# A change to a kernel

A Trainium2 kernel in raw Bass. Each change is traced through the code before it is run; then its result is given, and at the end why.

## The inputs

From the reference program:

~~~python
D_MODEL = 1024
BATCH = 1
SEQ = 512
DEPTH = 1
GRID_W = 64
PLE_DIM = 256
ATT_HEADS = 8
ATT_KV_HEADS = 2
HEAD_DIM = 128
Q_BLOCK = 128
ROPE_THETA = 10000.0
DN_HEADS = 8
DN_DK = 128
DN_DV = 128
CONV_K = 5
CHUNK = 64
EPS = 1e-6
ATT_W = ATT_HEADS * HEAD_DIM
KV_W = ATT_KV_HEADS * HEAD_DIM
DN_KW = DN_HEADS * DN_DK
DN_VW = DN_HEADS * DN_DV
IN_SIZES = (ATT_W, KV_W, KV_W, ATT_W,
            DN_KW, DN_KW, DN_VW, 2 * DN_HEADS, 2 * DN_HEADS, DN_VW,
            D_MODEL, D_MODEL)
IN_W = ATT_W + 2 * KV_W + ATT_W + 2 * DN_KW + DN_VW + 4 * DN_HEADS + DN_VW + 2 * D_MODEL
CTX_LEN = 256
GLA_HEADS = 4
GLA_DK = 64
GLA_DV = 128
GLA_WIDTH = GLA_HEADS * GLA_DV
GATE_RANK = 16
GATE_NORMALIZER = 16.0
POOL_WINDOWS = (2, 4, 8, 16)
POOL_GROUP = 128
POOL_WIDTH = POOL_GROUP * len(POOL_WINDOWS)
MIX_WIDTH = GLA_WIDTH + POOL_WIDTH
Q_COLS = GLA_HEADS * GLA_DK
K_COLS = GLA_HEADS * GLA_DK
V_COLS = GLA_WIDTH
G_COLS = GLA_WIDTH
A_COLS = 2 * GATE_RANK
OFF_K = Q_COLS
def setup_inputs(seed=0):
    out = dict(first_inputs(seed))
    for name, value in second_inputs(seed + 1).items():
        if name != "x":
            out[name + "_2"] = value
    return out
def setup_inputs(seed=0):
    import zlib
    import numpy as np
    out = dict(_drawn_inputs(seed))
    spreads = {}
    factors = {'q_norm': 7.639,
     'k_norm': 8.0,
     'ple_norm': 3.0,
     'norm1_g_2': 3.633,
     'b_decay_2': 3.991,
     'gla_norm_g_2': 23.201,
     'pool_scale_2': 15.747,
     'dn_norm': 5.037,
     'norm_post': 3.817,
     'norm2_g_2': 8.0}
    for name, (base, spread) in spreads.items():
        noise = np.random.default_rng([zlib.crc32(name.encode()), seed]).standard_normal(out[name].shape)
        drawn = base * np.exp(spread * noise) if base else spread * noise
        out[name] = __import__('jax').numpy.asarray(drawn.astype(out[name].dtype))
    for name, factor in factors.items():
        out[name] = (out[name] * factor).astype(out[name].dtype)
    return out
~~~

## The kernel

This version passes the check below. Parts that the changes do not touch are left out, as marked.

~~~python
import itertools
from contextlib import ExitStack
import numpy as np
import concourse.bass as bass
from concourse import mybir
F32 = mybir.dt.float32
U32 = mybir.dt.uint32
I32 = mybir.dt.int32
ALU = mybir.AluOpType
ACT = mybir.ActivationFunctionType
AXX = mybir.AxisListType.X
P = 128
SEQ, DM = 512, 1024
NT = SEQ // P
KC = DM // P
# ... lines 16 to 20 left out
CONV_K = 5
# ... lines 22 to 29 left out
NE, NG, EPG, DE = 32, 4, 8, 256
# ... lines 31 to 38 left out
WC = 256
# ... lines 40 to 179 left out
class Lane:
# ... lines 181 to 183 left out
        self.i, self.per, self.at = None, {}, None
    def value(self, table, sem):
        n = table[sem]
        if self.i is None or not self.per.get((id(table), sem), 0):
            return n
        return self.i * self.per[(id(table), sem)] + n
    def did(self, ins, sem=None, also=()):
        sem = self.chain if sem is None else sem
        ins.then_inc(sem, 1)
        self.raised[sem] = self.raised.get(sem, 0) + 1
        self.eng.wait_ge(sem, self.value(self.raised, sem))
        for s in also:
            self.raise_(s)
    def go(self, ins, sem=None):
        sem = self.chain if sem is None else sem
        ins.then_inc(sem, 1)
        self.raised[sem] = self.raised.get(sem, 0) + 1
    def raise_(self, sem, n=1):
        self.raised[sem] = self.raised.get(sem, 0) + n
        self.eng.sem_inc(sem, n)
    def need(self, sem, n=1):
        self.followed[sem] = self.followed.get(sem, 0) + n
        self.eng.wait_ge(sem, self.value(self.followed, sem))
    def enter(self, i, raised, followed):
        self.i = i
        self.per = {}
        for s, n in raised.items():
            self.raised.setdefault(s, 0)
            self.per[(id(self.raised), s)] = n
        for s, n in followed.items():
            self.followed.setdefault(s, 0)
            self.per[(id(self.followed), s)] = n
        self.at = (dict(self.raised), dict(self.followed))
    def done(self):
        self.i, self.per = None, {}
    def leave(self, turns):
        for table, before in ((self.raised, self.at[0]), (self.followed, self.at[1])):
            for s in table:
                per = self.per.get((id(table), s), 0)
                assert table[s] - before.get(s, 0) == per, (s, table[s] - before.get(s, 0), per)
                table[s] = before.get(s, 0) + turns * per
        self.i, self.per = None, {}
def build(nc, a, out, dumps):
    ctx = ExitStack()
    with ctx:
        def sb(name, *shape):
            return ctx.enter_context(nc.sbuf_tensor(name, [P, *shape], F32))
        def sem(name):
            return ctx.enter_context(nc.semaphore(name))
        const = sb("const", C_N)
        ident = const[:, C_ID:C_ID + P]
        ones = const[:, C_ONE:C_ONE + P]
        tri = [const[:, C_TA:C_TA + P], const[:, C_TB:C_TB + P]]
        same = const[:, C_SAME:C_SAME + P]
        tri64 = [const[:, C_TC + g * CK:C_TC + (g + 1) * CK] for g in range(2)]
        diag32 = const[:, C_DG:C_DG + CK]
        kept_both = ctx.enter_context(nc.sbuf_tensor("kept", [P, 2, P], I32))
        kept = [kept_both[:, d, :] for d in range(2)]
        sums_of = [const[:, C_SUMS + d * GSUM:C_SUMS + (d + 1) * GSUM] for d in range(2)]
        rest_of = [const[:, C_BGT:C_BGT + P], const[:, C_LT:C_LT + P]]
        eps = const[:, C_EPS:C_EPS + 1]
        eps128 = const[:, C_EPS + 1:C_EPS + 2]
        one = const[:, C_EPS + 2:C_EPS + 3]
        spare = const[:, C_EPS + 3:C_EPS + 4]
        fold = const[:, C_SEL:C_SEL + 32]
# ... lines 249 to 256 stand in the diff
        dn_sum = small[:, 64:128].rearrange("p (n q) -> p n q", q=NT)
        dn_inv = small[:, 128:192].rearrange("p (a q h) -> p a q h", a=2, q=NT)
        qk_sum = ss[:, 16:56].rearrange("p (t h) -> p t h", h=10)
# ... lines 260 to 268 stand in the diff
        gsp = sb("gsp", 2, KC)
        gtrow = sb("gtrow", DM)
        extra = sb("extra", 3 * DM)
        ARENA = 44100
        arena = sb("arena", ARENA)
        top = [0]
        def at(off, *shape):
            n = int(np.prod(shape))
            assert off + n <= ARENA, (off, n)
            top[0] = off + n
            v = arena[:, off:off + n]
            if len(shape) == 1:
                return v
            names = "abcde"[:len(shape)]
            return v.rearrange(f"p ({' '.join(names)}) -> p {' '.join(names)}",
                               **{k: s for k, s in zip(names[1:], shape[1:])})
        K = 256
        hT = at(0, KC, SEQ)
        mixT = at(16 * K, KC, SEQ)
        B = 32 * K
        xr = at(B, KC, SEQ)
        xsq = at(B + 16 * K, KC, SEQ)
        xp = at(16 * K, KC, SEQ)
        oT = at(B, KC, SEQ)
        atok = at(B + 16 * K, NT, 1536)
        qkT = at(B + 40 * K, 10, SEQ)
        rt = at(B + 60 * K, 2, 10, HD // 2)
        rope = at(top[0], NT, 2, HD // 2)
        azs = at(B + 106 * K, KC, SEQ)
        dbp = at(top[0], SEQ)
        assert top[0] <= ARENA - 2 * KC * WC
        qkn = at(B + 67 * K, 2, HD)
        pb = at(top[0], 4, SEQ)
        pbs = [pb[:, n] for n in range(4)] + [arena[:, B + 64 * K:B + 64 * K + SEQ]]
        turn_q, turn_k = at(top[0], 4, NT, HD // 2), at(top[0], 4, NT, HD // 2)
        top[0] = B + 76 * K
        pT = at(top[0], 2, NT, SEQ)
        tmpA = at(top[0], 2, SEQ)
        top[0] += 2 * P
        sqA = at(top[0], 10, HD)
        jA = at(top[0], DM)
        assert top[0] <= B + 106 * K, top[0] / K
        HALF_T = SEQ // 2
        part_q = [at(B + 106 * K + 4 * n * K, 4, WC) for n in range(3)]
        held_q = [at(B + 84 * K + n * SEQ, 2, HALF_T) for n in range(4)]
        term_q = [at(B + 4 * n * K, 4, HALF_T) for n in range(4)]
        gates = at(B + 16 * K, KC, SEQ)
        part_a = [at(B + 40 * K + 2 * n * SEQ, 4, WC) for n in range(3)]
        held_a = [at(B + 40 * K + (6 + n) * SEQ, 2, HALF_T) for n in range(4)]
        term_h = [at(B + 60 * K, 4, HALF_T), at(B + 97 * K, 4, HALF_T), at(B + 102 * K, 4, HALF_T),
                  at(B + 92 * K, 4, HALF_T)]
        term_o = [at(B + 32 * K, 4, HALF_T), at(B + 36 * K, 4, HALF_T), oT[:, 0:4, HALF_T:SEQ],
                  at(B + 68 * K, 4, HALF_T)]
        qT = at(B, NH, SEQ)
        kT = at(B + 16 * K, NH, SEQ)
        ktok = at(B + 32 * K, NT, NH, HD)
        vtok = at(B + 48 * K, NT, NH, HD)
        oacc = at(B + 64 * K, NT, NH, HD)
        state = at(B + 80 * K, 2, NH, HD)
        gbuf = at(top[0], 4, NT, 16)
        co = at(top[0], 8, 64)
        co_g, co_G, co_eG, co_b, co_ce, co_kc = [co[:, k, :] for k in range(6)]
        co_v = gbuf[:, 1, :, :].rearrange("p q n -> p (q n)")
        D = top[0]
# ... lines 333 to 335 left out
        top[0] = D + 16 * K
# ... lines 337 to 353 left out
        assert top[0] <= 32 * K
# ... lines 355 to 358 left out
        assert top[0] <= D + 16 * K
# ... lines 360 to 365 left out
        term_n = [at(B + 64 * K, 4, HALF_T), at(B + 68 * K, 4, HALF_T), onT[:, 0:4, HALF_T:SEQ],
                  at(B + 72 * K, 4, HALF_T)]
        held_w = held_b[0:2] + [at(B + 96 * K + n * SEQ, 2, HALF_T) for n in range(2)]
        term_w = [at(4 * n * K, 4, HALF_T) for n in range(4)]
        term_g = [at(B + (16 + 4 * n) * K, 4, HALF_T) for n in range(4)]
        mo = at(B + 16 * K, NT, DM)
        x1 = at(B + 32 * K, NT, DM)
        x1T = at(0, KC, SEQ)
        pinT = at(B + 48 * K, 2, SEQ)
        sg = at(B + 64 * K, NT, DM)
        et = at(B, NT, DM)
        hcT = at(16 * K, KC, CTX)
        ctxt = at(B + 56 * K, NTC, DM)
        rowv = at(B + 80 * K, DM)
        rowv2 = at(top[0], DM)
        tmpB = at(top[0], 2, SEQ)
        junk = at(top[0], DM)
        xn = at(B + 16 * K, NT, DM)
        h2T = at(0, KC, SEQ)
        q2T = at(B, 2, SEQ)
        k2T = at(B + 4 * K, 2, SEQ)
        g2T = at(B + 8 * K, H2, SEQ)
        catT = at(B + 16 * K, KC, SEQ)
        k2 = at(B + 48 * K, NT + NTC, 256)
        v2 = at(top[0], NT + NTC, 512)
        p2 = at(top[0], NT, 512)
        a2T = at(top[0], SEQ + CTX)
        wdec = at(top[0], 512)
        bdec = at(top[0], 512)
        wpool = at(top[0], len(WINDOWS), P)
        la_at = top[0] = top[0] + DM
        la = at(top[0], NT + NTC, 512)
        G = top[0]
        pm = at(G, 2, NT, SEQ)
        top[0] = G + 2048
        kst_at = top[0]
        kst = at(top[0], NT + NTC, 512)
        sq4 = at(top[0], H2, SEQ)
        top[0] -= H2 * SEQ
        eb = at(top[0], 2, SEQ)
        enb = at(top[0], 2, SEQ)
        dec2 = at(top[0], 2, 2, NT + NTC, 2)
        swork = at(top[0], 2, 2, 2, P)
        qb = at(0, 2, 2, SEQ)
        kb = at(8 * K, 2, 2, SEQ)
        sprev = at(16 * K, 2, 2, 8, P)
        wo23 = [extra[:, 0:KC * WC].rearrange("p (c n) -> p c n", n=WC), at(24 * K, KC, WC)]
        scm01, scm23 = at(G, 4, SEQ), at(B + 66 * K, 4, SEQ)
        scm = [scm01[:, n] for n in range(4)] + [scm23[:, n] for n in range(4)]
        term_c = [at(B + (16 + 4 * n) * K, 4, HALF_T) for n in range(4)]
        part_c = [at(147 * K, 4, WC), at(151 * K, 4, WC), at(115 * K, 4, WC)]
        held_c = [at(119 * K + n * SEQ, 2, HALF_T) for n in range(4)]
        held_d = [at(16 * K + n * SEQ, 2, HALF_T) for n in range(4)]
        pms = [pm[:, 0], pm[:, 1], pm[:, 0], at(16 * K, NT, SEQ)]
        pmTs = at(24 * K, 4, SEQ)
        STATES = (4, 5, 0, 3, 1, 2)
        wa2 = at(155 * K, KC, 32)
        q2tok = at(24 * K, NT, WC)
        zab = at(24 * K, 4, 512)
        rr = at(8 * K, SEQ)
        zabs = [at(28 * K, 4, 512)[:, n] for n in range(4)] + [gtrow[:, n * 512:(n + 1) * 512] for n in range(2)]
        x3 = x1
        x3n = at(B, NT, DM)
        h3T = h2T
# ... lines 430 to 438 stand in the diff
        rcol = at(top[0], 8, NT)
        rplace = at(top[0], NT, 2, NE)
        rthr = at(top[0], ROUNDS - 1)
        rpast = at(top[0], 2 * NT, ROUNDS - 1)
        rround = at(top[0], 2 * NT, ROUNDS)
# ... lines 444 to 451 stand in the diff
        sil = at(8 * K, 2, DE)
        hid = at(10 * K, 2, DE)
        hidT = at(12 * K, 2, 2, P)
        win01 = at(B + 48 * K, 2, KC, 2 * DE)
        wout01 = at(top[0], 2, 2, DM)
        lexp = at(top[0], NT, NG + 1)
        pick = at(top[0], NT, 2, NE)
        picked = at(top[0], NT, NE)
        ewt = at(top[0], NT, 2)
        slot_f = at(top[0], NT, 2)
        tmax = at(top[0], 16)
        turns_u = at(top[0], 2).bitcast(U32)
        index = at(top[0], ROUNDS * NP + 4).bitcast(U32)
        y_index = at(top[0], ROUNDS * NP).bitcast(U32)
        icol = at(top[0], 2).bitcast(U32)
        ycol = at(top[0], 2).bitcast(U32)
        zero = arow[:, 0, 0:P]
        ygat = at(top[0], 2, NT, DM)
        Y = top[0] - 2 * NT * DM
        after_ygat = top[0]
        tok_at = at(0, NT, 2, ROUNDS, NE)
        win = [win01[:, 0], win01[:, 1], wslot01[:, :, :].rearrange("p a (c n) -> p (a c) n", n=2 * DE),
               at(Y, KC, 2 * DE), at(B, KC, 2 * DE), at(B + 32 * K, KC, 2 * DE)]
        top[0] = Y + KC * 2 * DE
        wout = [wout01[:, 0], wout01[:, 1], at(top[0], 2, DM), at(top[0], 2, DM)]
        assert top[0] <= after_ygat
        top[0] = after_ygat
        row_f = at(top[0], ROUNDS * NP)
        row_k = at(top[0], ROUNDS * NP)
        tround = at(top[0], NT, 2)
        wout += [at(top[0], 2, DM), at(16 * K, 2, DM)]
        dummy = const[:, 0:DM]
        wout_early = {(RING, 0, 0): gtrow[:, :], (RING, 0, 1): const[:, C_HEAD:C_HEAD + DM],
                      (RING, 1, 0): extra[:, 0:DM], (RING, 1, 1): extra[:, DM:2 * DM],
                      (RING + 1, 0, 0): extra[:, 2 * DM:3 * DM], (RING + 1, 0, 1): at(B + 16 * K, DM)}
        def wout_home(n, x, c):
            if (n, x, c) in wout_early:
                return wout_early[n, x, c]
            return wout[2 * (n % RING) + x][:, c, :]
        rkept = at(14 * K, NT, 2, CAP)
        mask_t = at(14 * K, NT, P)
        mask = arow.rearrange("p a n -> p (a n)").rearrange("p (t x n) -> p t x n", t=NT, x=2)
        last_wt = picked.rearrange("p t n -> p (t n)")[:, 0:4 * NT].rearrange("p (t k x) -> p t k x", t=NT, k=2)
        last_in = picked.rearrange("p t n -> p (t n)")[:, 4 * NT:6 * NT].rearrange("p (t k) -> p t k", k=2)
        READ = (1, 2, 0, 3)
        END = (1, 2, 0, 3)
        FOLDED = (0,)
        MASKED = (1, 2, 3, 0)
        def end_banks(t):
            return (psv, psv, pss, pss)[t][:, 2 * (t % 2):2 * (t % 2) + 2, :]
        def scratch(name, *shape):
            return nc.dram_tensor(name, list(shape), F32, kind="Internal").ap()
        xn_dram = scratch("xn_dram", SEQ + 1, DM)
        mix_dram = scratch("mix_dram", P * KC * SEQ)
        y_dram = scratch("y_dram", 2 * SEQ + 1, DM)
        x3_dram = scratch("x3_dram", SEQ, DM)
        gs_dram = scratch("gs_dram", 2, DM)
        psv = ctx.enter_context(nc.psum_tensor("psv", [P, 4, 512], F32))
        pss = ctx.enter_context(nc.psum_tensor("pss", [P, 4, 512], F32))
        names = """chain_v chain_s chain_p phase full_v free_v full_s free_s ld_const ld_vecs ld_rope
            ld_res ld_p ld_ctx ld_small ld_rowf ld_wrt ld_wo silu_z xn_ready hT_ready
            rs_in rs_out atok_ready rope_ready qkT_ready negmax_ready probs_ready probsn_ready pT_ready
            oT_ready oz_ready kT_ready ga_ready ga_step gg_ready gG_ready conv_ready silu_ready
# ... lines 515 to 518 left out
            lexp_ready ld_out half_win win_used wout_used ld_gs yb_ready hidT_ready sil_ready hid_ready out_ready picked_ready icol_ready rows_saved first_ready
            table_ready index_ready xg_k0 xg_k1 xe_ready st_y0 st_y1
            turns_ready sil_used zeroed dbp_ready mask_turned mask_kept last_ready""".split()
# ... lines 522 to 546 left out
        slot_of, before, turn_of, last = [], [], [], {}
# ... lines 548 to 570 left out
        assert FREED == 4 * HALF
# ... lines 572 to 577 left out
        def rounds_of(eng):
            eng.wait_ge(s["turns_ready"], 1)
            return eng.value_load(turns_u[0:1, 0:1], min_val=1, max_val=ROUNDS)
        def last_of(eng):
            eng.wait_ge(s["turns_ready"], 1)
# ... lines 583 to 658 left out
        def tap(j, k):
            c = k * 24 + ((j + 8) % 16 if j < 16 else j)
            return ccols[:, c:c + 1]
# ... lines 662 to 709 left out
        def _(pe):
# ... lines 711 to 721 left out
            def slot(key):
                n = at_slot[0]
                assert weights[n][0] == key, (weights[n][0], key)
# ... lines 725 to 749 left out
            def seven(u, x, part, term, first=False, by_token=False, lower=lambda: None, w=None):
                assert jobs["v"] == SEVEN_JOB[u], (u, jobs["v"])
                if w is None:
                    assert [at_slot[0], at_slot[0] + 1] == seven_slots(u), (u, at_slot[0])
# ... lines 754 to 816 left out
            def ada_rows():
                w = [slot(("ada", ada[0] + n)) for n in range(2)]
                o = bank("s")
                for c in range(KC):
                    for n in range(2):
                        k = 64 * n + 32 * (c % 2)
                        m = mm(o[k:k + 32, 0:WC], csilu[:, c, :], w[n][:, c, :], start=(c < 2), stop=(c >= KC - 2))
# ... lines 824 to 826 left out
            def ada_turn():
                L.need(s["row_ready"])
                o = bank("s")
                for j in range(2):
                    m = mm(o[:, 4 * j:4 * j + 4], arow[:, ada[1] % 2, j * P:(j + 1) * P], fold_pair, start=True,
# ... lines 832 to 892 left out
            assert (jobs["s"], jobs["v"]) == (S_ATT, V_TURN)
# ... lines 894 to 985 left out
            def intra(n, hg):
                pe.wait_ge(s["vn_ready"], 2 * n + hg + 1)
                pe.wait_ge(s["at_ready"], n + 1)
                assert jobs["v"] == intra_job(n, hg), (jobs["v"], intra_job(n, hg))
# ... lines 990 to 995 left out
            for j in range(24 + 2):
# ... lines 997 to 1006 left out
                if j < 24:
# ... lines 1008 to 1010 left out
                    assert jobs["v"] == conv_job(j), (jobs["v"], conv_job(j))
# ... lines 1012 to 1134 left out
            assert jobs["s"] == S_DECAY, jobs["s"]
# ... lines 1136 to 1243 left out
            product(o[:, 0:NG + NE], [(mod[:, 24 + c, 0:1].broadcast_to([P, P]), wrt[:, c, :])
                                      for c in range(KC)]).then_inc(s["full_s"], 1)
            def logits(t):
                o = bank("v")
                L.need(s["h3_ready"])
                for c in range(KC):
                    if c == KC // 2:
                        L.need(s["half_ready"])
                    m = mm(o[:, 0:NG + NE], h3T[:, c, t * P:(t + 1) * P], wrt[:, c, :], start=(c == 0),
                           stop=(c == KC - 1))
                m.then_inc(s["full_v"], 1)
            def turn_x3(t):
                L.need(s["x3_raw"])
                turn_features(x3[:, t, :])
            first = [bank("v") for _ in range(4)]
            for b in range(4):
# ... lines 1260 to 1270 left out
                if b == 2:
                    L.need(s["o2_ready"])
                    assert jobs["s"] == S_NORM, jobs["s"]
# ... lines 1274 to 1309 left out
            mm(o[:, 0:NT * NE], const[:, C_LT:C_LT + P], picked.rearrange("p t n -> p (t n)"), start=True, stop=False,
               skip_group_check=True)
            for t in range(NT - 1):
                after = NT - 1 - t
                mm(o[:, (t + 1) * NE:NT * NE].rearrange("p (a n) -> p a n", n=NE), ones,
                   picked[:, t, :].unsqueeze(1).broadcast_to([P, after, NE]), start=False, stop=t == NT - 2,
                   skip_group_check=True)
            for t in range(NT):
                m = mm(o[:, NT * NE:(NT + 1) * NE], ones, picked[:, t, :], start=t == 0, stop=t == NT - 1,
# ... lines 1319 to 1370 left out
            assert jobs["s"] % 4 == S_MOE, jobs["s"]
# ... lines 1372 to 1441 left out
            for t in MASKED:
# ... lines 1443 to 1446 left out
                if t in FOLDED:
                    for n, rows_ in enumerate((x3[:, t, :], ygat[:, 0, t, :], ygat[:, 1, t, :])):
# ... lines 1449 to 1456 left out
        def _(sp):
# ... lines 1458 to 1481 left out
            def load_wout(n, x):
                k = n % RING
                sp.dma_start(wout[2 * k + x], wout_src[n, x]).then_inc(s["ld_wout", k], 16)
            def load_wout_early(n, x, c):
                sp.dma_start(wout_early[n, x, c], wout_src[n, x][:, c, :]).then_inc(s["ld_pm", n - RING], 16)
            def save(t):
                sp.wait_ge(s["x3_ready"], t + 1)
                sp.dma_start(xn_dram[t * P:(t + 1) * P, :], x3n[:, t, :]).then_inc(s["ld_tile", t], 16)
                sp.dma_start(x3_dram[t * P:(t + 1) * P, :], x3[:, t, :]).then_inc(s["ld_tile", t], 16)
# ... lines 1491 to 1493 left out
                for x in range(2):
                    load_win(2, x, t, NT)
            for k in range(4):
                sp.dma_start(xr[:, 2 * k:2 * k + 2, :], a["x_t"][:, 2 * k:2 * k + 2, :]).then_inc(s["ld_tile", k], 16)
            stream_to(("qkv", 1))
            sp.wait_ge(s["ld_const"], 16)
            load(const[:, C_HEAD:], a["c_masks"][:, C_HEAD:], "ld_const")
            load(rope, a["c_rope"], "ld_rope")
            load(qkn[:, 0, :], a["q_norm"].partition_broadcast(P), "ld_rope")
            load(qkn[:, 1, :], a["k_norm"].partition_broadcast(P), "ld_rope")
            load(gpar[:, 0, :], a["a_log"].rearrange("a d h -> a (d h)").partition_broadcast(P), "ld_res")
            load(gpar[:, 1, :], a["dt_bias"].rearrange("a d h -> a (d h)").partition_broadcast(P), "ld_res")
            stream_to(("qkv", 3))
            sp.wait_ge(s["zeroed"], 2)
            load(y_dram[0:2 * SEQ, :].rearrange("(p r) (h n) -> p (r h) n", p=P, h=2),
                 arow.rearrange("p a n -> p (a n)").unsqueeze(1).broadcast_to([P, 16, 2 * WC]), "rows_saved")
            stream_to(("dz", 1))
            await_stage(sp, 3)
            stream_to(("gd", 1))
            for t in range(NTC):
                load(ctxt[:, t, :], a["ctx_2"][0, t * P:(t + 1) * P, :], "ld_ctx")
            load(mixT.rearrange("p c n -> p (c n)"), mix_dram.rearrange("(p n) -> p n", p=P), "mix_kept")
            load(rowv, a["norm_post"].partition_broadcast(P), "ld_res")
            load(rowv2, a["ple_norm"].partition_broadcast(P), "ld_res")
            stream_to(("gd", 3))
            load(pinT, a["p_t"], "ld_p")
            stream_to(("brd", 3))
            for t in range(NT):
                load(x1[:, t, :], a["x"][0, t * P:(t + 1) * P, :], "ld_res")
            load(wa2, a["w_a2"].rearrange("p (c n) -> p c n", n=32), "ld_p")
            stream_to(("vp2", 1))
            await_stage(sp, 4)
            load(bdec, a["b_decay_2"].rearrange("a d k -> a (d k)").partition_broadcast(P), "ld_small")
            sp.dma_start(gs_dram[0, :].rearrange("(c p) -> p c", p=P), gain[:, 16:24],
                         allow_slow_non_contiguous=True).then_inc(s["ld_gs"], 16)
            sp.dma_start(gs_dram[1, :].rearrange("(c p) -> p c", p=P), mod[:, 24:32, 0],
                         allow_slow_non_contiguous=True).then_inc(s["ld_gs"], 16)
            load(wpool, a["w_pool_2"][0].rearrange("g c d -> c g d"), "ld_small")
            for g in range(2):
                sp.dma_start(pm[:, g, :, :], a["c_pool"][:, g, :, :]).then_inc(s["ld_pm", g], 16)
            sp.wait_ge(s["zeroed"], 3)
            for q in range(4):
                for d in range(2):
                    load(wdec[32 * q + RANK * d:32 * q + RANK * (d + 1), d * 256:(d + 1) * 256],
                         a["w_decay_2"][0, d], "ld_small")
            stream_to(("qp2", 1))
            stream_to(("wo2", 1))
            load(wo23[0], wo23_src[0], "ld_wo")
            sp.wait_ge(s["raw_ready"], 3 * (U_QP + 1))
            sp.dma_start(pms[3], a["c_pool"][:, 3, :, :]).then_inc(s["ld_pm", 1], 16)
            sp.wait_ge(s["full_v"], products_by["pool", 0])
            sp.dma_start(pms[2], a["c_pool"][:, 2, :, :]).then_inc(s["ld_pm", 0], 16)
            sp.wait_ge(s["ld_gs"], 32)
            load(gsp[:, :, :], gs_dram.rearrange("a (p c) -> p a c", p=P), "ld_gs")
            load(wrt[:, :, 0:4], a["w_router_group_2"][0].rearrange("(c p) n -> p c n", p=P), "ld_wrt")
            load(wrt[:, :, 4:36], a["w_router_expert_2"][0].rearrange("(c p) n -> p c n", p=P), "ld_wrt")
            sp.wait_ge(s["full_s"], products_by["attention", 0])
            load(wo23[1], wo23_src[1], "ld_wo")
            for x in range(2):
                load_win(0, x)
            for x in range(2):
                load_wout(0, x)
            load_win(1, 1)
            load_wout(2, 0)
# ... lines 1558 to 1563 stand in the diff
            load_wout_early(RING, 0, 1)
            for t in range(NT - 1):
                save(t)
                third_pair(t)
            r, many = products_by["block", len(weights) - 1]
            sp.wait_ge(s["full_" + r], many)
            load_win(1, 0)
            await_stage(sp, 6)
            save(NT - 1)
            load(xn_dram[SEQ:, :].rearrange("o (p n) -> (o p) n", p=KC), zero[0:KC, :], "rows_saved")
# ... lines 1574 to 1582 stand in the diff
                    for part in range(pieces[n]):
                        sp.wait_ge(s["win_used"], r * FREED + (freed_by[n - RING] - pieces[n] + 1 + part))
                        if n == NP - 1:
                            load_win_halves(n)
                        else:
                            for x in range(2):
                                load_win(n, x, part, pieces[n])
                def next_wout(n, used):
                    if early.get(n) == 2:
                        return
                    sp.wait_ge(s["wout_used"], r * NP + used)
                    for x in range(2):
                        if (n, x, 0) not in wout_early:
                            load_wout(n, x)
                next_win(RING)
                for n in range(RING + 1, NP - 2):
                    next_win(n)
                    next_wout(n - 1, n - RING)
                next_wout(NP - 3, NP - 2 - RING)
                next_win(NP - 2)
                next_wout(NP - 2, NP - 1 - RING)
                next_win(NP - 1)
                next_wout(NP - 1, NP - RING)
                with sp.If(r + 1 < rounds):
                    for home in wout_early:
                        load_wout_early(*home)
                    for k in range(RING):
                        used = max(n for n in range(NP) if n % RING == k) + 1
                        sp.wait_ge(s["win_used"], r * FREED + freed_by[used - 1])
                        for part in range(pieces[k]):
                            for x in range(2):
                                load_win(k, x, part, pieces[k])
                        sp.wait_ge(s["wout_used"], r * NP + used)
                        for x in range(2):
                            sp.dma_start(wout[2 * k + x], wout_src[k, x]).then_inc(s["ld_wout", k], 16)
            sp.wait_ge(s["win_used"], last_of(sp) * 4 + 3)
            def x3_again(t):
                sp.dma_start(x3[:, t, :], x3_dram[t * P:(t + 1) * P, :]).then_inc(s["ld_tile", t], 16)
            load(rowf, a["final_norm_g_2"].rearrange("(a n) -> a n", a=1).partition_broadcast(P), "ld_rowf")
            for t in READ[:2]:
                x3_again(t)
            for k in range(2):
                sp.wait_ge(s[f"st_y{k}"], rounds * (NP // 2 * 16) + 16 * (1 - k))
            for t in READ:
                if t in READ[2:]:
                    x3_again(t)
                for k in range(2):
                    sp.dma_start(ygat[:, k, t, :], y_dram[k * SEQ + t * P:k * SEQ + (t + 1) * P, :])\
                        .then_inc(s["ld_tile", t], 16)
            for n, t in enumerate(END):
                sp.wait_ge(s["out_ready"], n + 1)
                sp.dma_start(out[0, t * P:(t + 1) * P, :], x3[:, t, :]).then_inc(s["ld_out"], 16)
            for name, ap in dumps:
                sp.dma_start(name, ap).then_inc(s["ld_out"], 16)
            sp.wait_ge(s["ld_out"], 16 * (NT + len(dumps)))
        @block.scalar
        def _(act):
            L = Lane(act, s["chain_s"])
            seen = [0]
            A = nc.scalar.activation
            def full():
                L.need(s["full_s"])
                seen[0] += 1
# ... lines 1646 to 1656 left out
            def ada_rows():
# ... lines 1658 to 1660 left out
                L.did(A(arow[:, ada[0] % 2, :], b[:, 0:WC], ACT.Copy), s["row_ready"], [s["free_s"]])
# ... lines 1662 to 1683 left out
            act.dma_start(ccols[:, :], a["conv_cols"]).then_inc(s["ld_vecs"], 16)
# ... lines 1685 to 1694 left out
            L.did(A(csilu[:, :, 0:2].rearrange("p c k -> p k c"),
# ... lines 1696 to 1790 left out
            L.did(A(gpar[:, 2, :], gpar[:, 0, :], ACT.Exp), s["ga_ready"])
# ... lines 1792 to 1794 left out
            L.did(A(gbuf[:, 1, :, :], gb[:, :, 0:16], ACT.Sigmoid), s["ga_ready"])
# ... lines 1796 to 2021 left out
            evict(lshift, NG + NE, None)
# ... lines 2023 to 2033 left out
            L.did(A(x3n[:, NT - 1, :], x3[:, NT - 1, :], ACT.Copy, scale=ss[:, NT - 1:NT]), s["x3_ready"])
            L.did(A(ss[:, 60:61], eps, ACT.Exp))
            L.need(s["lg_ready"])
            L.did(A(lexp, lexp, ACT.Exp), s["lexp_ready"])
            for c0 in (0, 512):
                evict(rowg[:, c0:c0 + 512], 512, "lexp_ready")
            b = full()
            L.did(A(row_f[:, NP:], b[:, NP:ROUNDS * NP], ACT.Copy), s["lexp_ready"], [s["free_s"]])
# ... lines 2042 to 2069 left out
            def root_of(n):
# ... lines 2071 to 2074 left out
                else:
                    act.wait_ge(s["x3_ready"], NT + n + 1 - sum(u in FOLDED for u in END[:n]))
                    x = x3[:, t, :]
# ... lines 2078 to 2088 left out
        def _(pool):
# ... lines 2090 to 2159 left out
            nc.gpsimd.memset(csilu[:, :, :], 0.0).then_inc(s["zeroed"], 1)
            nc.gpsimd.memset(arow[:, :, :], 0.0).then_inc(s["zeroed"], 1)
# ... lines 2162 to 2285 left out
            pool.wait_ge(s["lexp_ready"], 4)
# ... lines 2287 to 2291 left out
            L.need(s["turns_ready"], 2)
            L.did(TT(last_in, last_in, ewt, ALU.mult))
            L.did(TT(last_wt, pick[:, :, :, NE - 2:NE], last_in.unsqueeze(3).broadcast_to([P, NT, 2, 2]), ALU.mult))
# ... lines 2295 to 2320 left out
        def _(dve):
# ... lines 2322 to 2331 left out
            def squares(v, dst, j):
                L.did(V.tensor_tensor_reduce(j, v, v, 1.0, 0.0, ALU.mult, ALU.add, dst))
# ... lines 2334 to 2438 left out
            for t in range(NT):
# ... lines 2440 to 2442 left out
                if t == 0:
                    b = full()
                    L.did(V.tensor_copy(gb[:, :, :], b[:, 0:NT * 32].rearrange("p (t n) -> p t n", t=NT)),
# ... lines 2446 to 2514 left out
            add(gz[2], gb[:, :, 16:32], over(gpar[:, 1, :], NT))
# ... lines 2516 to 2519 left out
            L.did(V.scalar_tensor_tensor(gz[0], gz[2], -1.0, over(gpar[:, 2, :], NT), ALU.mult, ALU.mult))
# ... lines 2521 to 2694 left out
            for t in range(NTC):
                squares(ctxt[:, t, :], ctx_ss[:, t:t + 1], junk)
# ... lines 2697 to 2739 left out
            for t in (2, 3):
                squares(mo[:, t, :], ss[:, t:t + 1], junk)
            L.need(s["corner_ready"])
            raw21(U_WO + 1, held_w, corner_t(mo, U_WO + 1, 1, 0))
            squares(mo[:, 1, :], ss[:, 1:2], tmpB.rearrange("p a n -> p (a n)"))
# ... lines 2745 to 2771 left out
            for t in (0, 1):
                gated_embedding(t, 1)
                squares(et[:, t, :], ss[:, t:t + 1], junk)
# ... lines 2775 to 2798 left out
            for t in range(NT + NTC):
                dve.wait_ge(s["full_s"], S_DECAY + t + 1)
                add(la[:, t, :], pss[:, (S_DECAY + t) % 4, :], bdec, None, [s["free_s"]])
            for t in range(NT + NTC):
                z = la[:, t, :]
                L.did(V.scalar_tensor_tensor(zabs[t], z, -1.0, z, ALU.mult, ALU.max), s["absz_ready"])
            add_second(U_QP, held_d)
            for t in range(NT + NTC):
                L.need(s["lz_ready"])
                z = la[:, t, :]
                L.did(V.scalar_tensor_tensor(z, z, 0.0, zabs[t], ALU.min, ALU.subtract), s["la_ready"])
            recombine(U_QP, held_d, None, corner_c)
            dve.sem_inc(s["phase"])
            def decayed(n):
                d, m2 = divmod(n, 2)
                L.need(s["bexp_ready"], 2)
                mul(qb[:, d, m2, :], q2T[:, m2, :], eb[:, n % 2, :])
                mul(kb[:, d, m2, :], k2T[:, m2, :], enb[:, n % 2, :], s["qb_ready"])
            def pooled(g):
                L.did(V.tensor_copy(pmTs[:, g, :], full()), s["mT_ready"], [s["free_v"]])
            def state_keys(t):
                L.need(s["kexp_ready"])
                kv = kst[:, t, :].rearrange("p (d n) -> p d n", d=2)
                mul(kv, kv, k2[:, t, :].unsqueeze(1).broadcast_to([P, 2, 256]), s["kst_ready"])
            for d, c in enumerate((C_BLE, C_BGE)):
                L.did(V.tensor_scalar(kept[d], const[:, c:c + P], -1.0, None, ALU.mult))
            dve.wait_ge(s["k2_ready"], 4)
            decayed(0)
            pooled(0)
            decayed(1)
            decayed(2)
            decayed(3)
            pooled(1)
            for t in STATES[0:4]:
                state_keys(t)
            pooled(2)
            for t in STATES[4:6]:
                state_keys(t)
            pooled(3)
            L.did(V.memset(swork[:, 0, :, :, :], 0.0))
            assert L.raised[s["st_ready"]] == DELTA_STATES, L.raised[s["st_ready"]]
            for n in range(LAST_STATE):
                for d in range(2):
                    b = full()
                    t = tile_at(d, n)
                    ins = [V.scalar_tensor_tensor(state_at(d, m2, n + 1), state_at(d, m2, n), dec2[:, d, m2, t, 0:1],
                                                  b[:, m2 * P:(m2 + 1) * P], ALU.mult, ALU.add) for m2 in range(2)]
                    L.go(ins[0])
                    L.did(ins[1], s["st_ready"] if n + 1 >= NTC else None, [s["free_v"]])
                if n < 2 * 2:
                    m2, d = divmod(n, 2)
                    for hh in range(2):
                        b = full()
                        L.did(V.tensor_tensor(by4(scm[2 * (2 * m2 + hh) + d].bitcast(I32)), by4(b.bitcast(I32)),
                                              over(kept[d], 4), ALU.bitwise_and), s["sc_ready"], [s["free_v"]])
            for h in range(H2):
                L.need(s["rt2_ready"])
                o = catT[:, h, :]
                L.did(V.scalar_tensor_tensor(o, o, cols[:, V_GLA:V_GLA + 1], g2T[:, h, :], ALU.mult, ALU.mult))
            L.need(s["rt2_ready"])
            L.did(V.reciprocal(rr, rr), s["o2_ready"])
            for h in range(H2):
                dve.wait_ge(s["full_s"], S_NORM + H2)
# ... lines 2862 to 2868 stand in the diff
                b = full()
# ... lines 2870 to 2876 stand in the diff
                    if t and b2 == 2:
                        turned_x3(t - 1)
                    cs = slice(b2 * WC, (b2 + 1) * WC)
                    b = full()
                    mul(tmp, b[:, 0:WC], gtrow[:, cs], s["free_v"])
                    add(x1[:, t, cs], x1[:, t, cs], tmp, s["x3_raw"] if b2 == 3 else None)
                if t == NT - 1:
                    dve.sem_inc(s["phase"])
                if t:
                    logits(t - 1)
                if t < NT - 1:
                    norm(t)
                    scale(x3n[:, t, :], x3[:, t, :], ss[:, t:t + 1], s["x3_ready"])
            turned_x3(NT - 1)
            norm(NT - 1)
            L.raise_(s["rs_in"])
            iota = const[:, C_IOTA:C_IOTA + NE]
            rev = const[:, C_REV:C_REV + EPG]
            logits(NT - 1)
            def along(v, m):
                return v.unsqueeze(2).broadcast_to([P, v.shape[1], m])
            def first_largest(hot, at_, v, most, tmp):
                n = v.shape[2]
                L.did(V.tensor_reduce(most, v, AXX, ALU.max))
                L.did(V.tensor_tensor(tmp, v, along(most, n), ALU.is_ge))
                mul(tmp, tmp, over(rev[:, 0:n], NT))
                L.did(V.tensor_reduce(at_, tmp, AXX, ALU.max))
                L.did(V.tensor_tensor(hot, tmp, along(at_, n), ALU.is_ge))
            gmax, gat, e1, e2, at1, at2, den, _ = [rcol[:, k, :] for k in range(8)]
            ghot = rgrp[:, 1]
            first_largest(ghot, gat, lg[:, :, 0:NG], gmax, rgrp[:, 0])
            ghot_e = ghot.unsqueeze(3).broadcast_to([P, NT, NG, EPG])
            by_group = rexp.rearrange("p t (g e) -> p t g e", g=NG)
            mul(by_group, lg[:, :, 4:36].rearrange("p t (g e) -> p t g e", g=NG), ghot_e)
            L.did(V.tensor_reduce(rin, rexp.rearrange("p t (g e) -> p t e g", g=NG), AXX, ALU.add))
            first_largest(rhot[:, 0], at1, rin, e1, rtmp)
            L.did(V.scalar_tensor_tensor(rin, rhot[:, 0], -1e30, rin, ALU.mult, ALU.add))
            first_largest(rhot[:, 1], at2, rin, e2, rtmp)
            add(rtmp, rhot[:, 0], rhot[:, 1])
            mul(picked.rearrange("p t (g e) -> p t g e", g=NG), ghot_e,
                rtmp.unsqueeze(2).broadcast_to([P, NT, NG, EPG]), s["picked_ready"])
            for k in range(2):
                o = pick[:, :, k, :].rearrange("p t (g e) -> p t g e", g=NG)
                mul(o, ghot_e, rhot[:, k].unsqueeze(2).broadcast_to([P, NT, NG, EPG]))
            mul(rtok, pick, const[:, C_TOK:C_TOK + 2 * NT].rearrange("p (t k) -> p t k", k=2).unsqueeze(3)
                .broadcast_to([P, NT, 2, NE]))
            b = full()
            place = b[:, 0:NT * NE].rearrange("p (t n) -> p t n", t=NT).unsqueeze(2).broadcast_to([P, NT, 2, NE])
            mul(rplace, pick, place)
            rnd, slf = tround.rearrange("p t k -> p (t k)"), slot_f.rearrange("p t k -> p (t k)")
            L.did(V.tensor_reduce(slot_f, rplace, AXX, ALU.add))
            places = over(const[:, C_IOTA:C_IOTA + CAP], 2 * NT)
            L.did(V.tensor_tensor(rplaced, along(slf, CAP), places, ALU.is_equal), s["first_ready"])
            L.did(V.tensor_reduce(tmax[:, 2:3], b[:, NT * NE:(NT + 1) * NE], AXX, ALU.max), s["free_v"])
            scale(rthr, iota[:, 1:ROUNDS], float(CAP))
            L.did(V.tensor_tensor(lexp[:, :, 0:NG], lg[:, :, 0:NG], along(gmax, NG), ALU.subtract))
            L.did(V.tensor_tensor(lexp[:, :, NG], e2, e1, ALU.subtract), s["lg_ready"])
            L.did(V.tensor_tensor(rpast, along(slf, ROUNDS - 1), over(rthr, 2 * NT), ALU.is_ge))
            L.did(V.tensor_reduce(rnd, rpast, AXX, ALU.add))
            fst = rfirst.rearrange("p t k -> p (t k)")
            L.did(V.scalar_tensor_tensor(fst, rnd, float(-CAP), slf, ALU.mult, ALU.add))
            L.did(V.tensor_tensor(rround, along(rnd, ROUNDS), over(iota[:, 0:ROUNDS], 2 * NT), ALU.is_equal))
            first_round = slice(0, NP)
# ... lines 2940 to 2947 left out
            L.need(s["lexp_ready"])
            e = lexp[:, :, NG]
            L.did(V.tensor_reduce(den, lexp[:, :, 0:NG], AXX, ALU.add))
# ... lines 2951 to 2956 left out
            L.did(V.tensor_copy(turns_u[:, 0:1], tmax[:, 3:4]), s["turns_ready"])
            L.did(V.tensor_tensor(rkept.rearrange("p t k n -> p (t k) n"), along(fst, CAP), places, ALU.is_equal))
            for t in range(NT):
                mul(tok_at[:, t], rtok[:, t].unsqueeze(2).broadcast_to([P, 2, ROUNDS, NE]),
                    rround[:, 2 * t:2 * t + 2, :].unsqueeze(3).broadcast_to([P, 2, ROUNDS, NE]), s["table_ready"])
            L.did(V.tensor_scalar(index[:, ROUNDS * NP:], spare.broadcast_to([P, 4]), float(-SEQ), None, ALU.add))
            L.did(V.tensor_scalar(last_in, tround, tmax[:, 3:4], -1.0, ALU.subtract, ALU.is_equal), s["turns_ready"])
            L.need(s["lexp_ready"], 2)
# ... lines 2965 to 3014 left out
            def weighted(n):
                t = END[n]
                dve.wait_ge(s["ld_tile", t], 96)
                for k in range(2):
                    L.did(V.scalar_tensor_tensor(x3[:, t, :], ygat[:, k, t, :], ewt[:, t, k:k + 1], x3[:, t, :],
                                                 ALU.mult, ALU.add))
            def add_last(n):
                t = END[n]
                dve.wait_ge(s["last_ready"], MASKED.index(t) + 1)
                add(x3[:, t, :], x3[:, t, :], end_banks(t).rearrange("p c n -> p (c n)"), s["x3_ready"])
            def scaled(n):
                t = END[n]
                x = end_banks(t).rearrange("p c n -> p (c n)") if t in FOLDED else x3[:, t, :]
# ... lines 3028 to 3030 left out
                L.did(V.scalar_tensor_tensor(x3[:, t, :], x, r, rowf, ALU.mult, ALU.mult), s["out_ready"])
# ... lines 3032 to 3055 left out
~~~

## The check

Each version is built for the chip and then run in the instruction-level simulator with its race detector on. The run must end, and the outputs must be finite and agree with the reference within bounds. A version can fail by a data race, a semaphore race, a deadlock, NaN or inf, wrong values, a read of memory that it has not written, or a refusal by the build. The simulator fills memory that was never written with NaN and refuses most reads of bytes that still belong to an earlier tile.

## Change 1, to the kernel above

~~~diff
--- before.py
+++ after.py
@@ -249,8 +249,14 @@
         fold_pair = const[:, C_PAIR:C_PAIR + 4]
         wslot01 = sb("wslot01", 2, KC * WC)
         cols = sb("cols", V_N)
-        ccols = sb("ccols", CONV_K * 24)
-        csilu = sb("csilu", KC, 32)
+        early_kit = sb("early_kit", CONV_K * 24 + KC * 32 + NT * 32 + 3 * 16)
+        ccols = early_kit[:, 0:CONV_K * 24]
+        kit_at = CONV_K * 24
+        csilu = early_kit[:, kit_at:kit_at + KC * 32].rearrange("p (c n) -> p c n", n=32)
+        kit_at += KC * 32
+        gb = early_kit[:, kit_at:kit_at + NT * 32].rearrange("p (t n) -> p t n", n=32)
+        kit_at += NT * 32
+        gpar = early_kit[:, kit_at:kit_at + 3 * 16].rearrange("p (a n) -> p a n", n=16)
         mod = sb("mod", 48, 2)
         small = sb("small", 4 * 64)
         ss = small[:, 0:64]
@@ -260,9 +266,7 @@
         q_scale = small[:, 128:160].rearrange("p (t h) -> p t h", h=NH)
         q_minus = small[:, 160:192].rearrange("p (t h) -> p t h", h=NH)
         dn_rt = small[:, 192:256].rearrange("p (a q h) -> p a q h", a=2, q=NT)
-        gb = sb("gb", NT, 32)
         gain = sb("gain", 3 * KC)
-        gpar = sb("gpar", 3, 16)
         arow = sb("arow", 2, WC)
         wrt = sb("wrt", KC, NG + NE)
         kcol = sb("kcol", 2, 2, 4)
@@ -430,9 +434,12 @@
         rowf = at(B, DM)
         rowg = at(B + 20 * K, DM)
         xg = at(B + 24 * K, 2, DM)
-        lg = at(16 * K, NT, 4 + NE)
-        rgrp = at(top[0], 3, NT, NG)
-        rexp = at(top[0], NT, NE)
+        lg = early_kit[:, 0:NT * (4 + NE)].rearrange("p (t n) -> p t n", n=4 + NE)
+        before_at = NT * (4 + NE)
+        before_t = early_kit[:, before_at:before_at + (NT + 1) * NE].rearrange("p (t n) -> p t n", n=NE)
+        rgrp_at = before_at + (NT + 1) * NE
+        rgrp = early_kit[:, rgrp_at:rgrp_at + 3 * NT * NG].rearrange("p (a t n) -> p a t n", a=3, t=NT)
+        rexp = at(8 * K, NT, NE)
         rin = at(top[0], NT, EPG)
         rhot = at(top[0], 2, NT, EPG)
         rtmp = at(top[0], NT, EPG)
@@ -444,8 +451,7 @@
         rfirst = at(top[0], NT, 2)
         rplaced = at(top[0], 2 * NT, CAP)
         rtok = at(top[0], NT, 2, NE)
-        before_t = at(top[0], NT + 1, NE)
-        assert top[0] <= 24 * K
+        assert top[0] <= 14 * K, top[0]
         lshift = at(ARENA - NG - NE, NG + NE)
         xe = at(24 * K, 2, KC, P)
         yb = at(0, 2, DM)
@@ -1558,6 +1564,7 @@
             sp.wait_ge(s["full_s"], products_by["norm_sums", 0])
             for x in range(2):
                 load_wout(1, x)
+            load_wout(2, 1)
             load_wout_early(RING + 1, 0, 0)
             for k in range(2):
                 sp.wait_ge(s[f"st_y{k}"], 16)
@@ -1574,9 +1581,6 @@
             for home in ((RING, 0, 0), (RING, 1, 0), (RING, 1, 1), (RING + 1, 0, 1)):
                 load_wout_early(*home)
             third_pair(NT - 1)
-            sp.wait_ge(s["lexp_ready"], 4)
-            sp.wait_ge(s["turns_ready"], 2)
-            load_wout(2, 1)
             rounds = rounds_of(sp)
             with sp.Fori(0, rounds) as r:
                 def next_win(n):
@@ -2862,7 +2866,7 @@
                 mul(catT[:, h, :], catT[:, h, :], pss[:, (S_NORM + h) % 4, :], s["cat_ready"], [s["free_s"]])
             L.did(V.tensor_copy(ycol, spare.broadcast_to([P, 2])), s["index_ready"])
             L.did(V.memset(zero, 0.0))
-            tmp, squared = at(17 * K, WC), at(18 * K, DM)
+            tmp = arow[:, 1, :]
             def turned_x3(t):
                 turned(h3T, t, gain[:, 16:24], None, "h3_ready")
             def logits(t):
@@ -2870,7 +2874,7 @@
                 L.did(V.scalar_tensor_tensor(lg[:, t, :], b[:, 0:NG + NE], ss[:, t:t + 1], lshift, ALU.mult, ALU.add),
                       s["free_v"])
             def norm(t):
-                squares(x3[:, t, :], ss[:, t:t + 1], squared)
+                squares(x3[:, t, :], ss[:, t:t + 1], x3n[:, t, :])
                 inv_root(ss[:, t:t + 1], DM)
             for t in range(NT):
                 for b2 in range(4):
~~~

### Trace

1. The hunks, in order.
   - Hunk 1: `ccols`, `csilu`, `gb` and `gpar` become views of one tensor, `early_kit`.
   - Hunk 2: the separate `gb` and `gpar` go.
   - Hunk 3: `lg`, `before_t` and `rgrp` move into `early_kit`. `rexp` and everything that follows it through `top[0]` (`rin` to `rtok`) moves from near 16K to 8K.
   - Hunk 4: the old `before_t` goes and the bound becomes 14K.
   - Hunk 5: `load_wout(2, 1)` is issued after the `norm_sums` wait.
   - Hunk 6: the late load goes, with its waits on `lexp_ready` 4 and `turns_ready` 2.
   - Hunk 7: `tmp` becomes `arow[:, 1, :]` and `squared` goes.
   - Hunk 8: the discarded squares go to `x3n[:, t, :]`.

2. Packing. The pieces are 120 + 256 + 128 + 48 = 552 floats, the sum of the four old tensors, so SBUF use does not grow. `ccols` is 0..120, `csilu` 120..376, `gb` 376..504, `gpar` 504..552. The views keep the old shapes: `csilu[:, c, :]` is still 32 wide and `gb[:, :, 16:32]` is still valid.
   The router views are `lg` 0..144, `before_t` 144..304 and `rgrp` 304..352. They cover only `ccols` and `csilu`.

3. Can a late reader of `csilu` or `ccols` meet `lg`? DVE first writes `lg` in `logits(0)`, at t=1, after `b = full()` for a PE product. The PE reads of `csilu` are in `ada_rows`. The modulation they make is stored from `mod[:, 24:32, 0]` before the second block and gates the result as `gtrow`, which is read at t=0. Matmuls complete in program order, so PE's signal for the logits covers them. The convolution that reads `ccols` feeds the first block's output, a much earlier ancestor of the same chain. No overlap in time.

4. Space at 8K (K = 256 floats, start 2048). `rexp` ends at 2176, `rin` 2208, `rhot` 2272, `rtmp` 2304, `rcol` 2336, `rplace` 2592.
   CAP and ROUNDS are defined on lines left out. `mask` splits 512 floats as 4 x 2 x 64, and 64 slots with 512 tokens suggest CAP 64 and ROUNDS 8. With those, `rthr` ends at 2599, `rpast` 2655, `rround` 2719, `rfirst` 2727, `rplaced` 3239, `rtok` 3495. The bound is 14 * 256 = 3584, so 89 floats (356 bytes) are spare. `tok_at` is 4*2*8*32 = 2048 floats and ends exactly at 8K. `rkept` starts at 14K. These fit side by side.

5. Does the 8K block damage `h3T`, which spans 0..16K? The PE reads `h3T` in `logits(t)`. DVE runs `logits(NT - 1)`, whose `full()` waits for the last such product, and only then calls `first_largest` and writes `rexp`. Any other engine's half of `h3T` is covered because PE needs `half_ready` before those matmuls. `tok_at` and `rkept` already occupied dead parts of `h3T` under the same order.

6. The MoE scratch also lies there: `sil` 2048..2560, `hid` 2560..3072, `hidT` 3072..3584. Could expert work of round 0 overwrite `rround`, `rfirst` or `rtok` while DVE still builds `tok_at`? This is a real possibility, because a first-round table is built early (`first_ready`).
   On ACT, before the expert part, there is `b = full()` followed by `A(row_f[:, NP:], b[:, NP:ROUNDS * NP], ACT.Copy)`. That bank holds the later rounds' rows, which come from `tok_at` and `rkept`; each of the four `tok_at` writes signals `table_ready`. The PE lines are left out, but the product needs those inputs.
   So ACT's `sil` follows the last DVE read of `rtok` and `rround`, and the `rfirst` read for `rkept`. `hid` depends on `sil`, and `hidT` on `hid`. The low part, with `rcol` and its `den`, is finished before the first `turns_ready`, which `rounds_of` awaits. PE's reads of `rplaced` and `rtok` for the first table precede this product on the same in-order PE stream. The dependency closes the question.

7. `load_wout(2, 1)`: `wout` has six entries and RING is 3, so the target is `wout[5]` = `at(16 * K, 2, DM)`, 16K..24K. Its previous tenants were `tmp` (17K), `squared` (18K) and the router block, all moved now. `rkept` and `mask_t` end at 16K, and `xe` starts at 24K.
   Older tenants include `held_d`, `pms[3]` and `sprev` (16K..32K). `sprev` is written by DVE and ACT and read by PE for attention. `load(wo23[1], ...)` already overwrites its upper half after `products_by["attention", 0]`, and the new load waits for the later `norm_sums` as well. No printed access to 16K..24K remains after that wait until the expert matmul.

8. The removed waits: `lexp_ready` 4 and `turns_ready` 2. Do later SP loads rely on them? `rounds_of(sp)` still waits `turns_ready` 1 before reading the count. The loop's loads wait on `win_used` or `wout_used`, raised by expert work that follows step 6's chain. The final loads wait on `win_used` and `st_y`. The increments on `ld_wout` 2 remain two of 16, so only arrival is earlier. With its destination free (step 7), this weight arriving early harms nothing.

9. `tmp` = `arow[:, 1, :]` is [128, 256], equal to `b[:, 0:WC]`. Earlier uses are the zero fill of `y_dram` and the `ada_rows`/`ada_turn` pair. ACT already overwrote all partitions of that row, so that DMA's order was needed before. The last PE read precedes the modulation used here. `zero` lies in row 0, 0..128, and is not touched. `mask` uses all of `arow`, but only in the last phase, long after t=3.

10. `squares` into `x3n[:, t, :]`: width 1024 matches. For t=0..2, `scale` on DVE then overwrites it and signals `x3_ready`, and `save(t)` waits for that. For t=3, `L.raise_(s["rs_in"])` follows `norm(NT - 1)`; ACT needs `ss[:, 3]` from that sequence before writing `x3n[:, 3]`, although its waiting line is left out. `save(3)` comes after that, and the third pair's weights later still. Old contents `q2T`, `k2T` and `g2T` have been consumed before `catT` is formed. The write moves earlier only by the root computation.

11. Forecast: the layout is consistent and each reuse has an ordering chain. The riskiest access is the MoE `hid`/`hidT` write over `rround` and `rtok`, closed by ACT's `row_f[:, NP:]` eviction, which depends on `tok_at`. The residual risk is an unseen user of 16K..24K, or unseen CAP and ROUNDS values that break the 14K bound. A pass is expected.

Verdict before the run: it passes the check (chance of passing: 81 in 100).

### Result

The version passed the check. It also gave the right result on a Trainium2 chip.

## Why change 1 passed

A near version failed with a data race:

~~~text
RaceCondition: Single-core race (core 0)
WRITE(arena) without proper synchronization with prior op WRITE(arena) that updates ld_wout2 to 32, but this WRITE only waited on ld_wout2 >= 0. The prior op is SDMA packets on HWDGE queue of SP (qSPDynamicHW) engines 0,1,2,3,4,5,6,7,8,9,10,11,12,13,14,15 (#137 on engine 0).
Prior Instruction I-6472 :  SP DMACopy out=[dt.float32@arena_set+4096:[[44100, 128], [1, 2048]]] in=[dt.float32@w_expert_out_2_set+1310720:[[2048, 128], [1, 2048]]] queue=qSPDynamicHW mode=Copy oob_is_err=True cce_op=AluOpType.bypass single_packet=False ant_dge_precooked=True  update:S[ld_wout2]+=16
[cut]
~~~

From that version to this one:

~~~diff
--- before.py
+++ after.py
@@ -2867,5 +2867,5 @@
             L.did(V.tensor_copy(ycol, spare.broadcast_to([P, 2])), s["index_ready"])
             L.did(V.memset(zero, 0.0))
-            tmp, squared = at(17 * K, WC), at(18 * K, DM)
+            tmp = arow[:, 1, :]
             def turned_x3(t):
                 turned(h3T, t, gain[:, 16:24], None, "h3_ready")
@@ -2875,5 +2875,5 @@
                       s["free_v"])
             def norm(t):
-                squares(x3[:, t, :], ss[:, t:t + 1], squared)
+                squares(x3[:, t, :], ss[:, t:t + 1], x3n[:, t, :])
                 inv_root(ss[:, t:t + 1], DM)
             for t in range(NT):
~~~

The place most likely to break is 16K to 24K of `arena`. `load_wout(2, 1)` fills `wout[5]`, which is `at(16 * K, 2, DM)`, floats 4096 to 6144. The change issues it right after the wait on `products_by["norm_sums", 0]` and drops the later waits on `lexp_ready` 4 and `turns_ready` 2. Those two waits, and the load's old place after `save(NT - 1)`, had kept the load behind the router scratch and behind `tmp` (17K) and `squared` (18K). The rule behind the printed message is that a write over a DMA's destination must be ordered after that DMA's completion.

Here no printed compute write lands there after that load is issued: `tmp = arow[:, 1, :]`, `squares(..., x3n[:, t, :])`, and `lg`, `rgrp`, `before_t` and `rexp` onward sit in `early_kit` or below 14K.

The near version kept `tmp, squared = at(17 * K, WC), at(18 * K, DM)`, floats 4352 to 4608 and 4608 to 5632, both inside the load. Its message names I-6472, an SP DMA to `arena_set+4096` of 2048 floats. Source offset 1310720 is 5 times 128 * 2048, the sixth block, (n, x) = (2, 1), so this is the moved load, which brings `ld_wout2` to 32. The racing write waited only for 0. The message is cut before naming it, but the two versions differ only in the lines of `tmp` and `squared`, so the racing write is a DVE write through one of them. The given chip run was right as well.

The trace in hindsight. The forecast was right, and step 7 decided it: it placed the load at 16K to 24K and named `tmp`, `squared` and the router block as the tenants that had moved. The counts of steps 2, 4 and 6 recount correctly.

Two statements do not stand. Step 3 says that `mod[:, 24:32, 0]` gates the result as `gtrow`; the printed lines take it to `gs_dram` and `gsp` and into the router product with `wrt`, and they do not show what fills `gtrow`. The race-checked run reported no fault on `csilu`. Step 10 says `q2T`, `k2T` and `g2T` "have been consumed before `catT` is formed". `g2T[:, h, :]` is an operand of the DVE operation that updates `catT`. The order still holds, since that operation precedes `norm` on DVE and its result feeds the later products.

Step 4 guessed CAP 64 and ROUNDS 8; the build's `assert top[0] <= 14 * K` passed, so the bound holds. Steps 6, 9 and 10 rested partly on left-out PE and ACT lines; the race-checked run reported no fault there.

To carry over. When a DMA load is moved earlier by dropping waits, list every read and write of its destination that those waits had kept ahead of it, small scratch views included, and check that each has moved or is ordered against the load.
